# Mask and identity constants staged as fp32 in scratch memory and cast to bf16 on chip by GpSimd

A Trainium2 kernel in raw Bass, reviewed for correctness before it was run.

## The reference

~~~python
import jax, jax.numpy as jnp
from jax import lax
import numpy as np
D_MODEL = 1024
BATCH = 1
SEQ = 256
DEPTH = 2
GRID_W = 64
CTX_LEN = 256
N_MIXERS = 2
N_SSD_LAYERS = (DEPTH + 1) // 2
N_ATTN_LAYERS = DEPTH // 2
EPS = 1e-6
SSM_EXPAND = 2
D_INNER = SSM_EXPAND * D_MODEL
SSM_HEADDIM = 64
SSM_HEADS = D_INNER // SSM_HEADDIM
SSM_STATE = 128
SSM_GROUPS = 4
SSM_HPG = SSM_HEADS // SSM_GROUPS
SSM_CONV = 5
SSM_CHUNK = 128
GN = SSM_GROUPS * SSM_STATE
CONV_DIM = D_INNER + 2 * GN
D_IN_PROJ = 2 * D_INNER + 2 * GN + 2 * SSM_HEADS
HEAD_DIM = 64
N_Q_HEADS = D_MODEL // HEAD_DIM
N_KV_HEADS = 4
GQA_GROUP = N_Q_HEADS // N_KV_HEADS
WINDOW = 128
ATTN_BLOCK = 128
ROPE_BASE = 10000.0
ROPE_PAIRS = HEAD_DIM // 4
QKV_DIM = (N_Q_HEADS + 2 * N_KV_HEADS) * HEAD_DIM
N_EXPERTS = 16
N_EXPERT_GROUPS = 4
EXPERTS_PER_GROUP = N_EXPERTS // N_EXPERT_GROUPS
TOPK_GROUPS = 1
TOP_K = 2
D_EXPERT = 512
D_SHARED = 512
kernel_name = 'hybrid_ssd_swa_moe_dit_prefix'
def rmsnorm(x, w):
    xf = x.astype(jnp.float32)
    y = xf * lax.rsqrt(jnp.mean(xf * xf, axis=-1, keepdims=True) + EPS)
    return y.astype(x.dtype) * w
def modulate(x, shift, scale):
    return x * (1 + scale) + shift
def axial_rope_tables(rows):
    row = jnp.repeat(jnp.arange(rows), GRID_W)
    col = jnp.tile(jnp.arange(GRID_W), rows)
    inv_freq = ROPE_BASE ** (-jnp.arange(ROPE_PAIRS, dtype=jnp.float32) / ROPE_PAIRS)
    ang = jnp.stack([row, col], axis=-1).astype(jnp.float32)[:, :, None] * inv_freq
    return jnp.cos(ang), jnp.sin(ang)
def axial_rope(x, cos, sin):
    lead = x.shape[:-1]
    xr = x.reshape(lead + (2, 2, ROPE_PAIRS))
    bshape = (1, x.shape[1]) + (1,) * (x.ndim - 3) + (2, ROPE_PAIRS)
    c = cos.reshape(bshape).astype(x.dtype)
    s = sin.reshape(bshape).astype(x.dtype)
    x1, x2 = xr[..., 0, :], xr[..., 1, :]
    out = jnp.stack([x1 * c - x2 * s, x2 * c + x1 * s], axis=-2)
    return out.reshape(x.shape)
def centred_dwconv(u, w, b):
    pad = (SSM_CONV - 1) // 2
    y = lax.conv_general_dilated(u, w[:, None, :].astype(u.dtype), window_strides=(1,),
                                 padding=[(pad, pad)], dimension_numbers=('NWC', 'WIO', 'NWC'),
                                 feature_group_count=u.shape[-1])
    return y + b
def ssd_chunked_scan(xs, dt, a_neg, bm, cm, h0, need_y):
    f32 = jnp.float32
    bsz, L = xs.shape[0], xs.shape[1]
    nc = L // SSM_CHUNK
    x_c = xs.astype(f32).reshape(bsz, nc, SSM_CHUNK, SSM_GROUPS, SSM_HPG, SSM_HEADDIM)
    dt_c = dt.astype(f32).reshape(bsz, nc, SSM_CHUNK, SSM_GROUPS, SSM_HPG)
    b_c = bm.astype(f32).reshape(bsz, nc, SSM_CHUNK, SSM_GROUPS, SSM_STATE)
    c_c = cm.astype(f32).reshape(bsz, nc, SSM_CHUNK, SSM_GROUPS, SSM_STATE)
    cum = jnp.cumsum(dt_c * a_neg.astype(f32).reshape(SSM_GROUPS, SSM_HPG), axis=2)
    dtx = dt_c[..., None] * x_c
    decay_end = jnp.exp(cum[:, :, -1:] - cum)
    states = jnp.einsum('bcjgn,bcjgh,bcjghp->bcghpn', b_c, decay_end, dtx)
    chunk_decay = jnp.exp(cum[:, :, -1])
    def step(h, inp):
        st, dec = inp
        return h * dec[..., None, None] + st, h
    final, h_prev = lax.scan(step, h0.astype(f32),
                             (jnp.moveaxis(states, 1, 0), jnp.moveaxis(chunk_decay, 1, 0)))
    if not need_y:
        return None, final
    h_prev = jnp.moveaxis(h_prev, 0, 1)
    idx = jnp.arange(SSM_CHUNK)
    causal = (idx[:, None] >= idx[None, :])[None, None, :, :, None, None]
    seg = cum[:, :, :, None] - cum[:, :, None, :]
    decay_in = jnp.exp(jnp.where(causal, seg, -jnp.inf))
    cb = jnp.einsum('bcign,bcjgn->bcijg', c_c, b_c)
    y_diag = jnp.einsum('bcijg,bcijgh,bcjghp->bcighp', cb, decay_in, dtx)
    y_off = jnp.einsum('bcign,bcghpn,bcigh->bcighp', c_c, h_prev, jnp.exp(cum))
    y = (y_diag + y_off).reshape(bsz, L, SSM_HEADS, SSM_HEADDIM)
    return y.astype(xs.dtype), final
def ssd_mixer(h_lat, h_ctx, in_w, conv_w, conv_b, dt_bias, a_log, d_skip, norm_w, out_w, need_ctx_out):
    bsz = h_lat.shape[0]
    a_f = -jnp.exp(a_log[0])
    a_b = -jnp.exp(a_log[1])
    def project(h):
        L = h.shape[1]
        zxbcdt = h @ in_w
        z = zxbcdt[..., :D_INNER]
        xbc = jax.nn.silu(centred_dwconv(zxbcdt[..., D_INNER:D_INNER + CONV_DIM], conv_w, conv_b))
        dt_raw = zxbcdt[..., D_INNER + CONV_DIM:]
        xs = xbc[..., :D_INNER].reshape(bsz, L, SSM_HEADS, SSM_HEADDIM)
        bm = xbc[..., D_INNER:D_INNER + GN].reshape(bsz, L, SSM_GROUPS, SSM_STATE)
        cm = xbc[..., D_INNER + GN:].reshape(bsz, L, SSM_GROUPS, SSM_STATE)
        dt_f = jax.nn.softplus(dt_raw[..., :SSM_HEADS] + dt_bias[0])
        dt_b = jax.nn.softplus(dt_raw[..., SSM_HEADS:] + dt_bias[1])
        return z, xs, bm, cm, dt_f, dt_b
    def bidirectional(z, xs, bm, cm, dt_f, dt_b, h0_f, h0_b, need_y):
        L = xs.shape[1]
        y_f, fin_f = ssd_chunked_scan(xs, dt_f, a_f, bm, cm, h0_f, need_y)
        y_b, fin_b = ssd_chunked_scan(jnp.flip(xs, 1), jnp.flip(dt_b, 1), a_b,
                                      jnp.flip(bm, 1), jnp.flip(cm, 1), h0_b, need_y)
        if not need_y:
            return None, fin_f, fin_b
        y = y_f + jnp.flip(y_b, 1) + xs * d_skip[:, None]
        y = rmsnorm(y.reshape(bsz, L, D_INNER) * jax.nn.silu(z), norm_w)
        return y @ out_w, fin_f, fin_b
    zeros = jnp.zeros((bsz, SSM_GROUPS, SSM_HPG, SSM_HEADDIM, SSM_STATE), jnp.float32)
    out_c, fin_f, fin_b = bidirectional(*project(h_ctx), zeros, zeros, need_ctx_out)
    out_l, _, _ = bidirectional(*project(h_lat), fin_f, fin_b, True)
    return out_l, out_c
def attn_mixer(h_lat, h_ctx, qkv_w, sink, out_w, cos, sin, need_ctx_out):
    f32 = jnp.float32
    bsz, S = h_lat.shape[0], h_lat.shape[1]
    n_ctx = h_ctx.shape[1]
    nb = S // ATTN_BLOCK
    scale = HEAD_DIM ** -0.5
    qd = N_Q_HEADS * HEAD_DIM
    kd = N_KV_HEADS * HEAD_DIM
    def project(h):
        L = h.shape[1]
        qkv = h @ qkv_w
        q = qkv[..., :qd].reshape(bsz, L, N_KV_HEADS, GQA_GROUP, HEAD_DIM)
        k = qkv[..., qd:qd + kd].reshape(bsz, L, N_KV_HEADS, HEAD_DIM)
        v = qkv[..., qd + kd:].reshape(bsz, L, N_KV_HEADS, HEAD_DIM)
        return q, k, v
    q_c, k_c, v_c = project(h_ctx)
    q_l, k_l, v_l = project(h_lat)
    q_l = axial_rope(q_l, cos, sin)
    k_l = axial_rope(k_l, cos, sin)
    sink_b = sink.astype(f32).reshape(N_KV_HEADS, GQA_GROUP)[:, :, None, None]
    qb = q_l.reshape(bsz, nb, ATTN_BLOCK, N_KV_HEADS, GQA_GROUP, HEAD_DIM)
    pad = ((0, 0), (ATTN_BLOCK, ATTN_BLOCK), (0, 0), (0, 0))
    kp = jnp.pad(k_l, pad).reshape(bsz, nb + 2, ATTN_BLOCK, N_KV_HEADS, HEAD_DIM)
    vp = jnp.pad(v_l, pad).reshape(bsz, nb + 2, ATTN_BLOCK, N_KV_HEADS, HEAD_DIM)
    k_win = jnp.concatenate([kp[:, o:o + nb] for o in range(3)], axis=2)
    v_win = jnp.concatenate([vp[:, o:o + nb] for o in range(3)], axis=2)
    s_loc = jnp.einsum('bnqkgd,bnjkd->bnkgqj', qb, k_win).astype(f32) * scale
    s_ctx = jnp.einsum('bnqkgd,bckd->bnkgqc', qb, k_c).astype(f32) * scale
    blk = jnp.arange(nb)[:, None, None]
    qpos = blk * ATTN_BLOCK + jnp.arange(ATTN_BLOCK)[None, :, None]
    kpos = (blk - 1) * ATTN_BLOCK + jnp.arange(3 * ATTN_BLOCK)[None, None, :]
    valid = (jnp.abs(kpos - qpos) <= WINDOW) & (kpos >= 0) & (kpos < S)
    s_loc = jnp.where(valid[None, :, None, None], s_loc, -jnp.inf)
    sink_l = jnp.broadcast_to(sink_b, s_loc.shape[:-1] + (1,))
    p = jax.nn.softmax(jnp.concatenate([s_ctx, s_loc, sink_l], axis=-1), axis=-1).astype(v_l.dtype)
    p_ctx = p[..., :n_ctx]
    p_loc = p[..., n_ctx:n_ctx + 3 * ATTN_BLOCK]
    o = (jnp.einsum('bnkgqc,bckd->bnqkgd', p_ctx, v_c)
         + jnp.einsum('bnkgqj,bnjkd->bnqkgd', p_loc, v_win))
    out_l = o.reshape(bsz, S, qd) @ out_w
    out_c = None
    if need_ctx_out:
        s_cc = jnp.einsum('bqkgd,bckd->bkgqc', q_c, k_c).astype(f32) * scale
        sink_c = jnp.broadcast_to(sink_b, s_cc.shape[:-1] + (1,))
        p_c = jax.nn.softmax(jnp.concatenate([s_cc, sink_c], axis=-1), axis=-1)[..., :n_ctx]
        o_c = jnp.einsum('bkgqc,bckd->bqkgd', p_c.astype(v_c.dtype), v_c)
        out_c = o_c.reshape(bsz, n_ctx, qd) @ out_w
    return out_l, out_c
def swiglu(t, wg, wu, wd):
    return (jax.nn.silu(t @ wg) * (t @ wu)) @ wd
def grouped_moe(h, router_w, router_bias, w_gate, w_up, w_down, sh_gate, sh_up, sh_down):
    shp = h.shape
    t = h.reshape(-1, shp[-1])
    n_tok = t.shape[0]
    scores = jax.nn.sigmoid((t @ router_w).astype(jnp.float32))
    biased = (scores + router_bias.astype(jnp.float32)).reshape(n_tok, N_EXPERT_GROUPS, EXPERTS_PER_GROUP)
    group_score = lax.top_k(biased, TOP_K)[0].sum(-1)
    _, g_idx = lax.top_k(group_score, TOPK_GROUPS)
    g_mask = jax.nn.one_hot(g_idx, N_EXPERT_GROUPS, dtype=jnp.float32).sum(1) > 0
    cand = jnp.where(g_mask[:, :, None], biased, -jnp.inf).reshape(n_tok, N_EXPERTS)
    _, e_idx = lax.top_k(cand, TOP_K)
    w = jnp.take_along_axis(scores, e_idx, axis=-1)
    w = w / w.sum(-1, keepdims=True)
    combine = (jax.nn.one_hot(e_idx, N_EXPERTS, dtype=jnp.float32) * w[..., None]).sum(1).astype(t.dtype)
    out = swiglu(t, sh_gate, sh_up, sh_down)
    for e in range(N_EXPERTS):
        out = out + combine[:, e:e + 1] * swiglu(t, w_gate[e], w_up[e], w_down[e])
    return out.reshape(shp)
def setup_inputs(seed: int = 0) -> dict:
    key = jax.random.key(seed)
    ks = jax.random.split(key, 32)
    nrm = jax.random.normal
    D = D_MODEL
    dt0 = jnp.exp(jax.random.uniform(ks[10], (N_SSD_LAYERS, 2, SSM_HEADS),
                                     minval=np.log(1e-3), maxval=np.log(1e-1)))
    return {
        'x': nrm(ks[0], (BATCH, SEQ, D)),
        'c': nrm(ks[1], (BATCH, D)),
        'ctx': nrm(ks[2], (BATCH, CTX_LEN, D)),
        'c_ctx': nrm(ks[3], (D,)),
        'ada_w': nrm(ks[4], (DEPTH, D, 6 * D)) * (0.5 * D ** -0.5),
        'ada_b': nrm(ks[5], (DEPTH, 6 * D)) * 0.02,
        'norm1_w': 1.0 + 0.05 * nrm(ks[6], (DEPTH, D)),
        'norm2_w': 1.0 + 0.05 * nrm(ks[7], (DEPTH, D)),
        'ssd_in_w': nrm(ks[8], (N_SSD_LAYERS, D, D_IN_PROJ)) * D ** -0.5,
        'ssd_conv_w': nrm(ks[9], (N_SSD_LAYERS, SSM_CONV, CONV_DIM)) * SSM_CONV ** -0.5,
        'ssd_conv_b': nrm(ks[11], (N_SSD_LAYERS, CONV_DIM)) * 0.02,
        'ssd_dt_bias': dt0 + jnp.log(-jnp.expm1(-dt0)),
        'ssd_a_log': jnp.log(jax.random.uniform(ks[12], (N_SSD_LAYERS, 2, SSM_HEADS), minval=1.0, maxval=16.0)),
        'ssd_d': 1.0 + 0.1 * nrm(ks[13], (N_SSD_LAYERS, SSM_HEADS)),
        'ssd_norm_w': 1.0 + 0.05 * nrm(ks[14], (N_SSD_LAYERS, D_INNER)),
        'ssd_out_w': nrm(ks[15], (N_SSD_LAYERS, D_INNER, D)) * D_INNER ** -0.5,
        'attn_qkv_w': nrm(ks[16], (N_ATTN_LAYERS, D, QKV_DIM)) * D ** -0.5,
        'attn_sink': 0.5 * nrm(ks[17], (N_ATTN_LAYERS, N_Q_HEADS)),
        'attn_out_w': nrm(ks[18], (N_ATTN_LAYERS, N_Q_HEADS * HEAD_DIM, D)) * (N_Q_HEADS * HEAD_DIM) ** -0.5,
        'router_w': nrm(ks[19], (D, N_EXPERTS)) * D ** -0.5,
        'router_bias': 0.01 * nrm(ks[20], (N_EXPERTS,)),
        'moe_w_gate': nrm(ks[21], (DEPTH, N_EXPERTS, D, D_EXPERT)) * D ** -0.5,
        'moe_w_up': nrm(ks[22], (DEPTH, N_EXPERTS, D, D_EXPERT)) * D ** -0.5,
        'moe_w_down': nrm(ks[23], (DEPTH, N_EXPERTS, D_EXPERT, D)) * D_EXPERT ** -0.5,
        'shared_w_gate': nrm(ks[24], (DEPTH, D, D_SHARED)) * D ** -0.5,
        'shared_w_up': nrm(ks[25], (DEPTH, D, D_SHARED)) * D ** -0.5,
        'shared_w_down': nrm(ks[26], (DEPTH, D_SHARED, D)) * D_SHARED ** -0.5,
        'final_norm_w': 1.0 + 0.05 * nrm(ks[27], (D,)),
    }
def reference(x, c, ctx, c_ctx, ada_w, ada_b, norm1_w, norm2_w, ssd_in_w, ssd_conv_w, ssd_conv_b,
              ssd_dt_bias, ssd_a_log, ssd_d, ssd_norm_w, ssd_out_w, attn_qkv_w, attn_sink, attn_out_w,
              router_w, router_bias, moe_w_gate, moe_w_up, moe_w_down, shared_w_gate, shared_w_up,
              shared_w_down, final_norm_w):
    rows = x.shape[1] // GRID_W
    cos, sin = axial_rope_tables(rows)
    silu_c = jax.nn.silu(c)
    silu_cc = jax.nn.silu(c_ctx)
    h, hc = x, ctx
    for l in range(DEPTH):
        need_ctx_out = l < DEPTH - 1
        j = l // N_MIXERS
        sh1, sc1, g1, sh2, sc2, g2 = jnp.split((silu_c @ ada_w[l] + ada_b[l])[:, None, :], 6, axis=-1)
        csh1, csc1, cg1, csh2, csc2, cg2 = jnp.split(silu_cc @ ada_w[l] + ada_b[l], 6)
        a_l = modulate(rmsnorm(h, norm1_w[l]), sh1, sc1)
        a_c = modulate(rmsnorm(hc, norm1_w[l]), csh1, csc1)
        if l % N_MIXERS == 0:
            out_l, out_c = ssd_mixer(a_l, a_c, ssd_in_w[j], ssd_conv_w[j], ssd_conv_b[j], ssd_dt_bias[j],
                                     ssd_a_log[j], ssd_d[j], ssd_norm_w[j], ssd_out_w[j], need_ctx_out)
        else:
            out_l, out_c = attn_mixer(a_l, a_c, attn_qkv_w[j], attn_sink[j], attn_out_w[j], cos, sin, need_ctx_out)
        h = h + g1 * out_l
        m_l = modulate(rmsnorm(h, norm2_w[l]), sh2, sc2)
        h = h + g2 * grouped_moe(m_l, router_w, router_bias, moe_w_gate[l], moe_w_up[l], moe_w_down[l],
                                 shared_w_gate[l], shared_w_up[l], shared_w_down[l])
        if need_ctx_out:
            hc = hc + cg1 * out_c
            m_c = modulate(rmsnorm(hc, norm2_w[l]), csh2, csc2)
            hc = hc + cg2 * grouped_moe(m_c, router_w, router_bias, moe_w_gate[l], moe_w_up[l], moe_w_down[l],
                                        shared_w_gate[l], shared_w_up[l], shared_w_down[l])
    return rmsnorm(h, final_norm_w)
_drawn_inputs = setup_inputs
def setup_inputs(seed=0):
    import zlib
    import numpy as np
    out = dict(_drawn_inputs(seed))
    spreads = {}
    factors = {'ssd_conv_b': 3.089, 'attn_sink': 36.163}
    for name, (base, spread) in spreads.items():
        noise = np.random.default_rng([zlib.crc32(name.encode()), seed]).standard_normal(out[name].shape)
        drawn = base * np.exp(spread * noise) if base else spread * noise
        out[name] = __import__('jax').numpy.asarray(drawn.astype(out[name].dtype))
    for name, factor in factors.items():
        out[name] = (out[name] * factor).astype(out[name].dtype)
    return out
~~~

## The kernel before

This version passed the check below.

Parts that the change does not touch are left out, as marked.

~~~python
from contextlib import ExitStack
import numpy as np
import concourse.bass as bass
from concourse import mybir
F32 = mybir.dt.float32
BF16 = mybir.dt.bfloat16
ALU = mybir.AluOpType
ACT = mybir.ActivationFunctionType
AX = mybir.AxisListType
P = 128
D = 1024
KD = D // P
S = 256
T = 2 * S
NT = T // P
EPS = 1e-6
DI = 2048
KI = DI // P
NH = 32
HP = 64
NG = 4
HG = NH // NG
GW = HG * HP
NCONV = (DI + 2 * NG * P) // P
TAPS = 5
PADS = (TAPS - 1) // 2
SEG = S + 2 * PADS
QH = 16
KVH = 4
HD = 64
SCALE = HD ** -0.5
WINDOW = 128
GRID_W = 64
NE = 16
FE = 512
KF = FE // P
NEG = -1e30
SLOTS = 6
SLOT = 2048
UC = 256
ADA_U = 6 * D // UC
XBC0 = DI
TILE_ORDER = [2, 3, 0, 1]
def host_constants():
    import ml_dtypes
    k = np.arange(P)
    ident = np.eye(P, dtype=np.float32)
    tri_f = (k[:, None] <= k[None, :]).astype(np.float32)
    tri_b = (k[:, None] >= k[None, :]).astype(np.float32)
    rope_m = np.zeros((P, P), np.float32)
    pairs = HD // 4
    for m in range(P):
        base, half = m - (m % (2 * pairs)), (m // pairs) % 2
        p = m % pairs
        if half == 0:
            rope_m[base + pairs + p, m] = -1.0
        else:
            rope_m[base + p, m] = 1.0
    tok = np.arange(S)
    pos = np.stack([tok // GRID_W, tok % GRID_W], axis=0).astype(np.float32)
    inv = (np.float32(10000.0) ** (-np.arange(pairs, dtype=np.float32) / np.float32(pairs))).astype(np.float32)
    axis = (k % HD) // (2 * pairs)
    ang = (pos[axis] * inv[k % pairs][:, None]).astype(np.float32)
    c32 = np.concatenate([ident, tri_f, tri_b, rope_m, np.cos(ang), np.sin(ang)], axis=1).astype(np.float32)
    mask_f = np.where(k[None, :] >= k[:, None], 0.0, NEG)
    mask_b = np.where(k[None, :] <= k[:, None], 0.0, NEG)
    am = []
    for b in range(S // P):
        diff = np.abs(np.arange(S)[None, :] - (b * P + k)[:, None])
        am += [np.where(diff <= WINDOW, 0.0, NEG), np.zeros((P, S))]
    c16 = np.concatenate([ident, mask_f, mask_b] + am, axis=1).astype(ml_dtypes.bfloat16)
    erev = np.tile(np.concatenate([np.arange(NE, 0, -1), np.arange(4, 0, -1)]).astype(np.float32), (P, 1))
    return c32, c16, erev
class Unit:
    def __init__(self, index, parts, arrived):
        self.index, self.parts, self.slot, self.arrived = index, parts, index % SLOTS, arrived
def plan_units(kinds):
    counts = [0] * SLOTS
    units, index = {}, 0
    for name, n, parts in kinds:
        units[name] = []
        for _ in range(n):
            counts[index % SLOTS] += 16 * parts
            units[name].append(Unit(index, parts, counts[index % SLOTS]))
            index += 1
    return units
def build(nc, a, out):
    units = plan_units([("ada0", ADA_U, 1), ("xbc", NCONV // 2, 1), ("ada1", ADA_U, 1), ("z", DI // UC, 1),
                        ("out", KD, 1), ("moe0", (NE + 1) * 6, 1), ("q", 4, 1), ("k", 1, 1), ("v", 1, 1),
                        ("ao", D // UC, 1), ("moe1", (NE + 1) * 6, 1)])
    order = [(n, v) for n in ("ada0", "xbc", "ada1", "z", "out") for v in range(len(units[n]))]
    order1 = [(n, v) for n in ("q", "k", "v", "ao") for v in range(len(units[n]))]
    with ExitStack() as ctx:
        def sb(name, shape, dt=F32):
            return ctx.enter_context(nc.sbuf_tensor(name, shape, dt))
        def sem(name):
            return ctx.enter_context(nc.semaphore(name))
        ring = sb("ring", [P, SLOTS, SLOT])
        hT = sb("hT", [P, KD, T])
        aT = sb("aT", [P, KD, T])
        big = sb("big", [P, 8192])
        ssb = sb("ssb", [P, 10240])
        tmp = sb("tmp", [P, 8192])
        c32 = sb("c32", [P, 4 * P + 2 * S])
        c16 = sb("c16", [P, 3 * P + 2 * T], BF16)
        erev = sb("erev", [P, NE + 4])
        ones = sb("ones", [P, P])
        mean = sb("mean", [P, P])
        par = sb("par", [P, 312])
        cs = sb("cs", [P, 2, KD])
        mod = sb("mod", [P, 2, 48, 2])
        amod = sb("amod", [P, 2, 2, KD, 2])
        rstd = sb("rstd", [P, T])
        rw = sb("rw", [P, KD, NE])
        rb = sb("rb", [P, NE])
        sink = sb("sink", [P, QH])
        comb = sb("comb", [P, NT, NE])
        dtb = sb("dtb", [P, 64])
        expa = sb("expa", [P, 64])
        dskip = sb("dskip", [P, NH])
        dt = sb("dt", [P, NT, 64])
        cum = sb("cum", [P, NT, 64])
        ncum = sb("ncum", [P, NT, 64])
        ecum = sb("ecum", [P, NT, 64])
        wdt = sb("wdt", [P, NT, 64])
        cdec = sb("cdec", [P, NT, 64])
        cumT = sb("cumT", [64, T])
        small = sb("small", [P, 16])
        ps = ctx.enter_context(nc.psum_tensor("ps", [P, 8, 512], F32))
        ident, tri_f, tri_b = c32[:, 0:P], c32[:, P:2 * P], c32[:, 2 * P:3 * P]
        rope_m, cosT, sinT = c32[:, 3 * P:4 * P], c32[:, 4 * P:4 * P + S], c32[:, 4 * P + S:4 * P + 2 * S]
        identb = c16[:, 0:P]
        dmask = [c16[:, P:2 * P], c16[:, 2 * P:3 * P]]
        amask = [c16[:, 3 * P + b * T:3 * P + (b + 1) * T] for b in range(2)]
        xtok = big[:, 0:4096].rearrange("p (t n) -> p t n", t=NT)
        xs = big[:, :].rearrange("p (t n) -> p t n", t=NT)
        BT = ssb[:, 0:2048].rearrange("p (g n) -> p g n", g=NG)
        CT = ssb[:, 2048:4096].rearrange("p (g n) -> p g n", g=NG)
        BK = ssb[:, 4096:6144].rearrange("p (t n) -> p t n", t=NT)
        E = ssb[:, 6144:10240].rearrange("p (b h i) -> p b h i", b=2, h=16)
        wdtw = ssb[:, 6144:6656].rearrange("p (k n) -> p k n", k=KD)
        sp = [ssb[:, 6656 + 256 * n:6912 + 256 * n] for n in range(8)]
        packs = tmp[:, 0:384].rearrange("p (i n) -> p i n", i=3)
        pre = [tmp[:, 520 * n:520 * n + 520].rearrange("p (s n) -> p s n", s=2) for n in range(3)]
        cacc = [tmp[:, 1560 + 512 * n:2072 + 512 * n] for n in range(2)]
        xsT = [tmp[:, 2584 + 512 * n:3096 + 512 * n] for n in range(2)]
        dtx = [[tmp[:, 1024 * b + 512 * d:1024 * b + 512 * d + 512] for d in range(2)] for b in range(2)]
        wx = [tmp[:, 2048 + 512 * n:2560 + 512 * n] for n in range(2)]
        H = [[tmp[:, 3072 + 512 * (3 * d + n):3584 + 512 * (3 * d + n)] for n in range(3)] for d in range(2)]
        yb = [tmp[:, 6144 + 512 * n:6656 + 512 * n] for n in range(2)]
        cbs = [tmp[:, 7168 + 512 * n:7680 + 512 * n] for n in range(2)]
        yT = ssb[:, 0:8192].rearrange("p (k n) -> p k n", k=KI)
        junk = ssb[:, 8192:10240]
        sz = [tmp[:, 512 * n:512 * n + 512] for n in range(2)]
        acc = big[:, 0:4096].rearrange("p (t n) -> p t n", t=NT)
        hid = big[:, 4096:6144].rearrange("p (k n) -> p k n", k=KF)
        sg = [big[:, 6144 + 512 * n:6656 + 512 * n] for n in range(2)]
        rt = [tmp[:, 64 * n:64 * n + 64] for n in range(16)]
        QT = big[:, 0:2048].rearrange("p (c n) -> p c n", c=8)
        KT = big[:, 2048:3072].rearrange("p (c n) -> p c n", c=2)
        V = big[:, 3072:4096].rearrange("p (t n) -> p t n", t=NT)
        O = big[:, 4096:6144].rearrange("p (b n) -> p b n", b=2)
        oT = big[:, 6144:8192].rearrange("p (k n) -> p k n", k=8)
        rq = [ssb[:, 512 * n:512 * n + 512] for n in range(2)]
        pr = [ssb[:, 1024 + 512 * n:1536 + 512 * n] for n in range(2)]
        prT = [ssb[:, 2048 + 512 * n:2560 + 512 * n] for n in range(2)]
        KX = ssb[:, 5120:6144].rearrange("p (c n) -> p c n", c=2)
        rmx = ssb[:, 3072:3104]
        mxa = ssb[:, 3104:3136]
        nmx = ssb[:, 3136:3168]
        den = ssb[:, 3168:3200]
        esk = ssb[:, 3200:3232]
        rden = ssb[:, 3232:3264]
        fnw = ssb[:, 4096:5120]
        fin = ssb[:, 6144:8192].rearrange("p (t n) -> p t n", t=2)
        fsq = ssb[:, 8192:9216]
        n_consts, n_packs, n_x, n_bc = 3, 9, 2, 5
        s_const, s_pack, s_x, s_bc = sem("consts_in"), sem("packs_in"), sem("x_in"), sem("rows_in")
        s_set = sem("memsets")
        s_w = [sem(f"unit_in{n}") for n in range(SLOTS)]
        s_pkT, s_par, s_cs = sem("packs_turned"), sem("params_ready"), sem("silu_c")
        s_xT, s_hd, s_ha = sem("x_turned"), sem("hT_by_dve"), sem("hT_by_act")
        s_ada, s_mod = sem("ada_units"), sem("mod_ready")
        s_sq, s_ms, s_rv, s_rs, s_nx, s_a = (sem("squares"), sem("mean_square"), sem("recip_ms"), sem("rstd_ready"),
                                             sem("normed"), sem("modulated"))
        s_ip, s_pre, s_conv, s_sil = sem("in_proj"), sem("conv_input"), sem("conv_done"), sem("conv_silu")
        s_tr, s_trev = sem("xbc_turned"), sem("xbc_tokens")
        s_dt, s_sp, s_dA, s_cum, s_cumv, s_exps = (sem("dt_raw"), sem("softplus_steps"), sem("dA_ready"),
                                                   sem("cum_ready"), sem("cum_copied"), sem("decays"))
        s_spe = sem("softplus_exp")
        s_wdt, s_cT, s_cTv = sem("wdt_ready"), sem("cum_turned"), sem("cumT_ready")
        s_v = sem("dve_chain")
# ... lines 193 to 209 left out
        s_es0, s_esk, s_o, s_ot, s_otv, s_ao = sem("sink_minus_max"), sem("sink_exp"), sem("o_ready"), sem("o_turned"), sem("oT_ready"), sem("attn_out")
        s_ft, s_fc, s_fs, s_fr, s_fq, s_fo, s_fw, s_fin = (sem("final_turned"), sem("final_copied"), sem("final_square"),
                                                     sem("final_recip"), sem("final_rstd"), sem("final_ready"),
                                                     sem("final_w_in"), sem("out_written"))
        NOUT = [2 * NT, NT]
        TOK = [T, S]
        GU0 = [0, (NE + 1) * KF]
        Y0 = [0, (NE + 1) * NOUT[0]]
        def unit_free(name, v):
            return {"ada0": (s_ada, v + 1), "ada1": (s_ada, ADA_U + v + 1), "xbc": (s_ip, 2 * (v + 1)),
                    "z": (s_z, 2 * (v + 1)), "out": (s_op, v + 1), "q": (s_q, v + 1), "k": (s_kv, 1),
                    "v": (s_kv, 3), "ao": (s_ao, 2 * (v + 1))}[name]
        def expert_free(l, n, j):
            e = (NE + 1) * l + n
            if j in (0, 2):
                return s_gf, 2 * e + 1 + j // 2
            if j in (1, 3):
                return s_gu, GU0[l] + KF * n + j + 1
            if j == 4:
                return s_y4, e + 1
            return s_yn4, Y0[l] + NOUT[l] * (n + 1)
        def cols(w, c0, width):
            return w[:, c0:c0 + width].rearrange("(k p) n -> p k n", p=P)
        def unit_source(name, v):
            if name in ("ada0", "ada1"):
                return cols(a["ada_w"][int(name[3])], v * UC, UC)
            if name == "xbc":
                c0 = XBC0 + DI + v * UC if v < 4 else XBC0 + (v - 4) * UC
                return cols(a["ssd_in_w"][0], c0, UC)
            if name == "z":
                return cols(a["ssd_in_w"][0], v * UC, UC)
            if name == "out":
                return cols(a["ssd_out_w"][0], v * P, P)
            if name == "q":
                return cols(a["attn_qkv_w"][0], v * UC, UC)
            if name == "k":
                return cols(a["attn_qkv_w"][0], QH * HD, UC)
            if name == "v":
                return cols(a["attn_qkv_w"][0], QH * HD + KVH * HD, UC)
            if name == "ao":
                return cols(a["attn_out_w"][0], v * UC, UC)
        def slot(u, k=KD):
            return ring[:, u.slot, :].rearrange("p (k n) -> p k n", k=k)
        def arrived(eng, u, n=0):
            eng.wait_ge(s_w[u.slot], u.arrived + n * 16)
        block = ctx.enter_context(nc.Block())
        @block.sync
        def _(sp_):
            sp_.dma_start(c32[:, :], a["c32"]).then_inc(s_const, 16)
            sp_.dma_start(c16[:, :], a["c16"]).then_inc(s_const, 16)
            sp_.dma_start(erev[:, :], a["erev"]).then_inc(s_const, 16)
            packed = [(0, 0, a["ssd_conv_w"][0].rearrange("t (c p) -> (t c) p", p=P)),
                      (0, 120, a["final_norm_w"].rearrange("(c p) -> c p", p=P)),
                      (1, 0, a["ada_b"].rearrange("l (c p) -> (l c) p", p=P)),
                      (1, 96, a["norm1_w"].rearrange("l (c p) -> (l c) p", p=P)),
                      (1, 112, a["norm2_w"].rearrange("l (c p) -> (l c) p", p=P)),
                      (2, 0, a["ssd_norm_w"].rearrange("l (c p) -> (l c) p", p=P)),
                      (2, 16, a["ssd_conv_b"].rearrange("l (c p) -> (l c) p", p=P)),
                      (2, 40, a["c"].rearrange("l (c p) -> (l c) p", p=P)),
                      (2, 48, a["c_ctx"].rearrange("(c p) -> c p", p=P))]
            for i, r, src in packed:
                sp_.dma_start(packs[r:r + src.shape[0], i, :], src).then_inc(s_pack, 16)
            sp_.dma_start(xtok[:, 0:2, :], a["x"][0].rearrange("(t p) n -> p t n", p=P)).then_inc(s_x, 16)
            sp_.dma_start(xtok[:, 2:4, :], a["ctx"][0].rearrange("(t p) n -> p t n", p=P)).then_inc(s_x, 16)
            events = []
            def load(name, v):
                u = units[name][v]
                if u.index >= SLOTS:
                    s, n = events[u.index - SLOTS]
                    sp_.wait_ge(s, n)
                sp_.dma_start(slot(u, KI if name == "out" else KD), unit_source(name, v)).then_inc(s_w[u.slot], 16)
                events.append(unit_free(name, v))
            def expert_units(l, n, gate, up, down):
                for j in range(6):
                    u = units[f"moe{l}"][j]
                    if not isinstance(n, int):
                        s, c = expert_free(l, n - 1, j)
                        sp_.wait_ge(s, c)
                    else:
                        s, c = events[u.index - SLOTS]
                        sp_.wait_ge(s, c)
                    h = j // 2
                    if j < 4:
                        src = (gate, up)[j % 2][:, h * UC:(h + 1) * UC].rearrange("(k p) n -> p k n", p=P)
                        dst = slot(u)
                    else:
                        src = down[(j - 4) * 2 * P:(j - 3) * 2 * P, :].rearrange("(k p) n -> p k n", p=P)
                        dst = slot(u, 2)
                    sp_.dma_start(dst, src).then_inc(s_w[u.slot], 16)
            def moe(l):
                expert_units(l, 0, a["shared_w_gate"][l], a["shared_w_up"][l], a["shared_w_down"][l])
                with sp_.Fori(0, NE) as e:
                    one = bass.ds(e, 1)
                    expert_units(l, e + 1, a["moe_w_gate"][l, one].rearrange("o k n -> (o k) n"),
                                 a["moe_w_up"][l, one].rearrange("o k n -> (o k) n"),
                                 a["moe_w_down"][l, one].rearrange("o k n -> (o k) n"))
                for n in range(NE + 1):
                    events.extend(expert_free(l, n, j) for j in range(6))
            for name, v in order:
                load(name, v)
            moe(0)
            for name, v in order1:
                load(name, v)
            moe(1)
            for t in range(2):
                sp_.wait_ge(s_fo, t + 1)
                sp_.dma_start(out[0, t * P:(t + 1) * P, :], fin[:, t, :]).then_inc(s_fin, 16)
            sp_.wait_ge(s_fin, 32)
        @block.gpsimd
        def _(pool):
            pool.memset(ones[:, :], 1.0).then_inc(s_set, 1)
            pool.memset(mean[:, :], 1.0 / D).then_inc(s_set, 1)
            pool.wait_ge(s_pkT, 1)
            for n in range(3):
                pool.memset(pre[n][:, :, 0:PADS], 0.0).then_inc(s_set, 1)
                pool.memset(pre[n][:, :, PADS + S:SEG], 0.0).then_inc(s_set, 1)
            def heads(v, col):
                return v[:, col:col + HG].unsqueeze(2).to_broadcast([P, HG, HP])
            def per_head(v):
                return v.rearrange("p (h n) -> p h n", h=HG)
            pool.wait_ge(s_trev, 20)
            pool.wait_ge(s_wdt, 1)
            for g in range(NG):
                cg = slice(g * GW, (g + 1) * GW)
                for q, (d, t) in enumerate([(0, 2), (1, 3), (0, 3), (1, 2), (0, 0), (1, 1)]):
                    n = 6 * g + q
                    if n >= 2:
                        pool.wait_ge(s_b4, 7 * ((n - 2) // 6) + (n - 2) % 6 + 2)
                    pool.tensor_tensor(per_head(wx[n % 2]), per_head(xs[:, t, cg]), heads(wdt[:, t, :], d * NH + g * HG),
                                       ALU.mult).then_inc(s_wx, 1)
                for i, t in enumerate(TILE_ORDER):
                    s = 4 * g + i
                    if s >= 2:
                        pool.wait_ge(s_Y, s - 1)
                    for d in range(2):
                        pool.tensor_tensor(per_head(dtx[s % 2][d]), per_head(xs[:, t, cg]),
                                           heads(dt[:, t, :], d * NH + g * HG), ALU.mult).then_inc(s_dtx, 1)
                    pool.wait_ge(s_dtx, 2 * s + 2)
                    pool.tensor_tensor(per_head(xs[:, t, cg]), per_head(xs[:, t, cg]), heads(dskip[:, :], g * HG),
                                       ALU.mult).then_inc(s_pl, 1)
                    pool.wait_ge(s_pl, s + 1)
                    pool.wait_ge(s_yo, s + 1)
                    pool.tensor_tensor(xs[:, t, cg], xs[:, t, cg], yb[s % 2], ALU.add).then_inc(s_y, 1)
        @block.scalar
        def _(act):
            act.dma_start(wdtw, a["ssd_in_w"][0][:, DI + NCONV * P:DI + NCONV * P + 64].rearrange("(k p) n -> p k n", p=P))\
                .then_inc(s_bc, 16)
            act.dma_start(rw[:, :, :], a["router_w"].rearrange("(k p) n -> p k n", p=P)).then_inc(s_bc, 16)
            rows = [(dtb[:, :], a["ssd_dt_bias"].rearrange("l d h -> (l d h)")),
                    (expa[:, :], a["ssd_a_log"].rearrange("l d h -> (l d h)")),
                    (dskip[:, :], a["ssd_d"].rearrange("l h -> (l h)")),
                    (rb[:, :], a["router_bias"]), (sink[:, :], a["attn_sink"].rearrange("l h -> (l h)"))]
            for dst, src in rows:
                act.dma_start(dst, src.partition_broadcast(P)).then_inc(s_bc, 16)
            act.wait_ge(s_par, 1)
            act.activation(cs[:, :, :], par[:, 296:312].rearrange("p (c k) -> p c k", c=2), ACT.Silu).then_inc(s_cs, 1)
            for k in range(1, KD, 2):
                act.wait_ge(s_xT, k + 1)
                act.copy(hT[:, k, :], ps[:, (k + 1) % 8, :]).then_inc(s_ha, 1)
            def norm_modulate(l, m, n, ready):
                i = 2 * l + m
                for k in range(KD):
                    ready(k)
                    act.activation(aT[:, k, 0:n], hT[:, k, 0:n], ACT.Square).then_inc(s_sq, 1)
                act.wait_ge(s_rv, i + 1)
                act.activation(rstd[:, 0:n], rstd[:, 0:n], ACT.Sqrt).then_inc(s_rs, 1)
                if i == 0:
                    act.wait_ge(s_mod, 3)
                elif l == 1 and m == 0:
                    act.wait_ge(s_mod, 6)
                for k in range(KD):
                    act.wait_ge(s_nx, KD * i + k + 1)
                    for q in range(n // S):
                        ins = act.activation(aT[:, k, q * S:(q + 1) * S], aT[:, k, q * S:(q + 1) * S], ACT.Identity,
                                             bias=mod[:, l, 24 * m + k, q:q + 1], scale=amod[:, l, m, k, q:q + 1])
                    ins.then_inc(s_a, 1)
            def ready0(k):
                if k % 2:
                    act.wait_ge(s_ha, k // 2 + 1)
                else:
                    act.wait_ge(s_hd, k // 2 + 1)
            norm_modulate(0, 0, T, ready0)
            act.wait_ge(s_sp, 2)
            act.activation(sp[1], sp[1], ACT.Exp, scale=-1.0).then_inc(s_spe, 1)
            act.wait_ge(s_bc, 16 * 7)
            act.activation(expa[:, :], expa[:, :], ACT.Exp).then_inc(s_spe, 1)
            def decays():
                act.wait_ge(s_cumv, 4)
                act.activation(ecum[:, :, :], cum[:, :, :], ACT.Exp).then_inc(s_exps, 1)
                act.activation(cdec[:, :, :], cdec[:, :, :], ACT.Exp).then_inc(s_exps, 1)
                act.activation(wdt[:, :, :], wdt[:, :, :], ACT.Exp).then_inc(s_exps, 1)
            def conv_in(i):
                act.wait_ge(s_ip, i + 1)
                if i >= 3:
                    act.wait_ge(s_conv, i - 2)
                else:
                    act.wait_ge(s_set, 8)
                act.copy(pre[i % 3][:, :, PADS:PADS + S], ps[:, i % 3, :].rearrange("p (s n) -> p s n", s=2))\
                    .then_inc(s_pre, 1)
            def conv_silu(i):
                act.wait_ge(s_conv, i + 1)
                if i < 4:
                    dst = BT[:, i, :]
                elif i < 8:
                    dst = CT[:, i - 4, :]
                else:
                    dst = xsT[i % 2]
                    if i >= 10:
                        act.wait_ge(s_tr, i - 5)
                act.activation(dst, cacc[i % 2], ACT.Silu).then_inc(s_sil, 1)
            def tokens(i):
                if 4 <= i < 8:
                    return
                j = i if i < 4 else i - 4
                act.wait_ge(s_tr, j + 1)
                src = ps[:, 3 + j % 2, :].rearrange("p (t n) -> p t n", t=NT)
                dst = BK[:, :, i * P:(i + 1) * P] if i < 4 else xs[:, :, (i - 8) * P:(i - 7) * P]
                act.copy(dst, src).then_inc(s_trev, 1)
            for i in range(NCONV + 3):
                if i < NCONV:
                    conv_in(i)
                if 0 <= i - 1 < NCONV:
                    conv_silu(i - 1)
                if 0 <= i - 3 < NCONV:
                    tokens(i - 3)
            decays()
            for s in range(4 * NG):
                g, t = s // 4, TILE_ORDER[s % 4]
                if s >= 2:
                    act.wait_ge(s_Y, s - 1)
                for q in range(4):
                    act.wait_ge(s_R, 4 * s + q + 1)
                    for j in range(4):
                        h = 4 * q + j
                        col = (h // HG) * NH + g * HG + h % HG
                        ins = act.activation(E[:, s % 2, h, :], ps[:, q, j * P:(j + 1) * P], ACT.Exp,
                                             bias=ncum[:, t, col:col + 1])
                    ins.then_inc(s_E, 1)
            for b in range(16):
                act.wait_ge(s_z, b + 1)
                if b >= 2:
                    act.wait_ge(s_zy, b - 1)
                act.activation(sz[b % 2], ps[:, b % 4, :], ACT.Silu).then_inc(s_sz, 1)
            act.wait_ge(s_zy, 16)
            for t in range(NT):
                act.activation(junk, xs[:, t, :], ACT.Square, accum_out=small[:, t:t + 1]).then_inc(s_ss, 1)
# ... lines 456 to 519 left out
        def _(pe):
            pe.wait_ge(s_const, 16 * n_consts)
            pe.wait_ge(s_pack, 16 * n_packs)
            for i, rows in enumerate((P, P, 56)):
                ins = pe.transpose(ps[:, 0, i * P:i * P + rows], packs[0:rows, i, :], ident[0:rows, 0:rows])
            ins.then_inc(s_pkT, 1)
            pe.wait_ge(s_x, 32)
            for k in range(KD):
                if k == 7:
                    pe.wait_ge(s_par, 1)
                for t in range(NT):
                    ins = pe.transpose(ps[:, (k + 1) % 8, t * P:(t + 1) * P], xtok[:, t, k * P:(k + 1) * P], ident)
                ins.then_inc(s_xT, 1)
            def ada(l, bank):
# ... lines 534 to 542 left out
            def mean_square(i, n, bank):
# ... lines 544 to 546 left out
                ins.then_inc(s_ms, 1)
            pe.wait_ge(s_set, 2)
            pe.wait_ge(s_hd, 4)
            pe.wait_ge(s_ha, 4)
# ... lines 551 to 560 left out
            def turn_chunk(i):
# ... lines 562 to 568 left out
                for t in range(NT):
                    ins = pe.transpose(ps[:, 3 + j % 2, t * P:(t + 1) * P], src[:, t * P:(t + 1) * P], ident)
                ins.then_inc(s_tr, 1)
            for i in range(NCONV + 2):
# ... lines 573 to 593 left out
                if i == 10:
                    pe.wait_ge(s_cumv, 1)
                    for t in range(NT):
                        ins = pe.transpose(ps[0:64, 5, t * P:(t + 1) * P], cum[:, t, :], ident)
                    ins.then_inc(s_cT, 1)
            pe.wait_ge(s_pre, NCONV)
            ada(1, 0)
            def cb(g):
                if g:
                    pe.wait_ge(s_b4v, 7 * g)
                else:
                    pe.wait_ge(s_trev, 20)
                for t in range(NT):
                    ins = pe.matmul(ps[:, 4, t * P:(t + 1) * P], BT[:, g, t * P:(t + 1) * P],
                                    CT[:, g, t * P:(t + 1) * P], start=True, stop=True)
                ins.then_inc(s_b4, 1)
            def states(g):
                for q, (d, t) in enumerate([(0, 2), (1, 3), (0, 3), (1, 2), (0, 0), (1, 1)]):
                    pe.wait_ge(s_b4v, 7 * g + q + 1)
                    pe.wait_ge(s_wx, 6 * g + q + 1)
                    pe.matmul(ps[:, 4, :], BK[:, t, g * P:(g + 1) * P], wx[q % 2], start=True, stop=True).then_inc(s_b4, 1)
            def cum_rows(s):
                g, t = s // 4, TILE_ORDER[s % 4]
                for q in range(4):
                    if s:
                        pe.wait_ge(s_E, 4 * (s - 1) + q + 1)
                    d = q // 2
                    bank = ps[:, q, :].rearrange("p (h i) -> p h i", h=4)
                    pe.matmul(bank, identb, dmask[d].unsqueeze(1).to_broadcast([P, 4, P]), start=True, stop=False,
                              skip_group_check=True)
                    for j in range(4):
                        h = 4 * q + j
                        col = d * NH + g * HG + h % HG
                        ins = pe.matmul(bank[:, j, :], ident[0:64, col:col + 1].to_broadcast([64, P]),
                                        cumT[:, t * P:(t + 1) * P], start=False, stop=(j == 3), skip_group_check=True)
                    ins.then_inc(s_R, 1)
            def y_off(s):
                g, t = s // 4, TILE_ORDER[s % 4]
                if s:
                    pe.wait_ge(s_yo, s)
                pe.wait_ge(s_b4v, 7 * g + 7)
                lhs = CT[:, g, t * P:(t + 1) * P]
                if t != 2:
                    ins = pe.matmul(ps[:, 6, :], lhs, H[0][{3: 0, 0: 1, 1: 2}[t]], start=True, stop=True)
                if t != 3:
                    ins = pe.matmul(ps[:, 7, :], lhs, H[1][{2: 0, 1: 1, 0: 2}[t]], start=True, stop=True)
                ins.then_inc(s_off, 1)
            def y_diag(s):
                pe.wait_ge(s_dtx, 2 * s + 2)
                pe.wait_ge(s_M, 2 * s + 2)
                for h in range(HG):
                    for d in range(2):
                        ins = pe.matmul(ps[:, 5, h * HP:(h + 1) * HP], E[:, s % 2, d * HG + h, :],
                                        dtx[s % 2][d][:, h * HP:(h + 1) * HP], start=(d == 0), stop=(d == 1))
                ins.then_inc(s_Y, 1)
            pe.wait_ge(s_mod, 4)
            pe.wait_ge(s_cTv, 1)
            pe.wait_ge(s_exps, 3)
            cb(0)
            states(0)
            cum_rows(0)
            for s in range(4 * NG):
                if s + 1 < 4 * NG:
                    cum_rows(s + 1)
                y_off(s)
                y_diag(s)
                if s % 4 == 3 and s // 4 + 1 < NG:
                    cb(s // 4 + 1)
                    states(s // 4 + 1)
            pe.wait_ge(s_E, 16 * NG)
            for b in range(16):
                u = units["z"][b // 2]
                arrived(pe, u)
                if b >= 4:
                    pe.wait_ge(s_sz, b - 3)
                w = slot(u)
                for i in range(2):
                    t = 2 * (b % 2) + i
                    for k in range(KD):
                        ins = pe.matmul(ps[:, b % 4, i * UC:(i + 1) * UC], aT[:, k, t * P:(t + 1) * P], w[:, k, :],
                                        start=(k == 0), stop=(k == KD - 1))
                ins.then_inc(s_z, 1)
            pe.wait_ge(s_yn, NT)
            for k in range(KI):
                if k >= 4:
                    if k % 2:
                        pe.wait_ge(s_yta, (k - 4) // 2 + 1)
                    else:
                        pe.wait_ge(s_ytd, (k - 4) // 2 + 1)
                for t in range(NT):
                    ins = pe.transpose(ps[:, 4 + k % 4, t * P:(t + 1) * P], xs[:, t, k * P:(k + 1) * P], ident)
                ins.then_inc(s_yt, 1)
            pe.wait_ge(s_sz, 16)
            for m in range(KD):
                u = units["out"][m]
                arrived(pe, u)
                if m >= 4:
                    pe.wait_ge(s_h1, m - 3)
                w = slot(u, KI)
                for k in range(KI):
                    if m == 0:
                        if k % 2:
                            pe.wait_ge(s_yta, k // 2 + 1)
                        else:
                            pe.wait_ge(s_ytd, k // 2 + 1)
                    ins = pe.matmul(ps[:, m % 4, :], w[:, k, :], yT[:, k, :], start=(k == 0), stop=(k == KI - 1))
                ins.then_inc(s_op, 1)
            def moe_pe(l):
# ... lines 702 to 751 left out
                for k in range(KD):
                    for t in range(nt):
                        ins = pe.transpose(ps[:, k, t * P:(t + 1) * P], acc[:, t, k * P:(k + 1) * P], ident)
                    ins.then_inc(s_mt, 1)
            pe.wait_ge(s_ytd, 8)
# ... lines 757 to 806 left out
            def turn_probs(n):
# ... lines 808 to 810 left out
                for j in range(NT):
                    ins = pe.transpose(ps[:, 2 + n % 2, j * P:(j + 1) * P], pr[n % 2][:, j * P:(j + 1) * P], ident)
                ins.then_inc(s_pt, 1)
            def pv(n):
# ... lines 815 to 829 left out
            for k in range(8):
                for t in range(2):
                    ins = pe.transpose(ps[:, k // 2, (k % 2) * S + t * P:(k % 2) * S + (t + 1) * P],
                                       O[:, t, k * P:(k + 1) * P], ident)
                if k % 2:
                    ins.then_inc(s_ot, 1)
# ... lines 836 to 851 left out
            for t in range(2):
                for c in range(2):
                    pe.wait_ge(s_h2, 2 * KD)
                    for k in range(4):
                        ins = pe.transpose(ps[:, 2 * t + c, k * P:(k + 1) * P], hT[:, 4 * c + k, t * P:(t + 1) * P], ident)
                    ins.then_inc(s_ft, 1)
        @block.vector
# ... lines 859 to 1146 left out
_INS = ["x", "c", "ctx", "c_ctx", "ada_w", "ada_b", "norm1_w", "norm2_w", "ssd_in_w", "ssd_conv_w", "ssd_conv_b",
# ... lines 1148 to 1150 left out
def kernel(**inputs):
    import concourse.bacc as bacc
    from concourse.bass_utils import run_bass_kernel_spmd
    nc = bacc.Bacc("TRN2", target_bir_lowering=False, num_devices=1)
    arrays = {n: np.ascontiguousarray(inputs[n]) for n in _INS}
    arrays["c32"], arrays["c16"], arrays["erev"] = host_constants()
    aps = {n: nc.dram_tensor(f"in_{n}", v.shape, mybir.dt.from_np(v.dtype), kind="ExternalInput").ap()
           for n, v in arrays.items()}
    out = nc.dram_tensor("out", (1, S, D), F32, kind="ExternalOutput").ap()
# ... lines 1160 to 1163 left out
~~~

## The change

The bf16 constant block (identity, two scan masks, attention masks) is now built on the host as fp32, so the host code no longer needs a bf16 numpy type. The sync queue loads it into a window of the scratch tensor `tmp`, and GpSimd casts it into the resident bf16 tile `c16` with one copy. The copy adds one increment to the memset semaphore. The wait that protects the reused scratch is raised to the new total, and a new wait for that total protects the first use of the constants.

~~~diff
--- before.py
+++ after.py
@@ -41,9 +41,8 @@
 ADA_U = 6 * D // UC
 XBC0 = DI
 TILE_ORDER = [2, 3, 0, 1]
 def host_constants():
-    import ml_dtypes
     k = np.arange(P)
     ident = np.eye(P, dtype=np.float32)
     tri_f = (k[:, None] <= k[None, :]).astype(np.float32)
     tri_b = (k[:, None] >= k[None, :]).astype(np.float32)
@@ -67,9 +66,9 @@
     am = []
     for b in range(S // P):
         diff = np.abs(np.arange(S)[None, :] - (b * P + k)[:, None])
         am += [np.where(diff <= WINDOW, 0.0, NEG), np.zeros((P, S))]
-    c16 = np.concatenate([ident, mask_f, mask_b] + am, axis=1).astype(ml_dtypes.bfloat16)
+    c16 = np.concatenate([ident, mask_f, mask_b] + am, axis=1).astype(np.float32)
     erev = np.tile(np.concatenate([np.arange(NE, 0, -1), np.arange(4, 0, -1)]).astype(np.float32), (P, 1))
     return c32, c16, erev
 class Unit:
     def __init__(self, index, parts, arrived):
@@ -139,8 +138,9 @@
         BK = ssb[:, 4096:6144].rearrange("p (t n) -> p t n", t=NT)
         E = ssb[:, 6144:10240].rearrange("p (b h i) -> p b h i", b=2, h=16)
         wdtw = ssb[:, 6144:6656].rearrange("p (k n) -> p k n", k=KD)
         sp = [ssb[:, 6656 + 256 * n:6912 + 256 * n] for n in range(8)]
+        c16f = tmp[:, 512:512 + 3 * P + 2 * T]
         packs = tmp[:, 0:384].rearrange("p (i n) -> p i n", i=3)
         pre = [tmp[:, 520 * n:520 * n + 520].rearrange("p (s n) -> p s n", s=2) for n in range(3)]
         cacc = [tmp[:, 1560 + 512 * n:2072 + 512 * n] for n in range(2)]
         xsT = [tmp[:, 2584 + 512 * n:3096 + 512 * n] for n in range(2)]
@@ -255,9 +255,9 @@
         block = ctx.enter_context(nc.Block())
         @block.sync
         def _(sp_):
             sp_.dma_start(c32[:, :], a["c32"]).then_inc(s_const, 16)
-            sp_.dma_start(c16[:, :], a["c16"]).then_inc(s_const, 16)
+            sp_.dma_start(c16f, a["c16"]).then_inc(s_const, 16)
             sp_.dma_start(erev[:, :], a["erev"]).then_inc(s_const, 16)
             packed = [(0, 0, a["ssd_conv_w"][0].rearrange("t (c p) -> (t c) p", p=P)),
                       (0, 120, a["final_norm_w"].rearrange("(c p) -> c p", p=P)),
                       (1, 0, a["ada_b"].rearrange("l (c p) -> (l c) p", p=P)),
@@ -318,8 +318,10 @@
         @block.gpsimd
         def _(pool):
             pool.memset(ones[:, :], 1.0).then_inc(s_set, 1)
             pool.memset(mean[:, :], 1.0 / D).then_inc(s_set, 1)
+            pool.wait_ge(s_const, 16 * n_consts)
+            pool.tensor_copy(c16[:, :], c16f).then_inc(s_set, 1)
             pool.wait_ge(s_pkT, 1)
             for n in range(3):
                 pool.memset(pre[n][:, :, 0:PADS], 0.0).then_inc(s_set, 1)
                 pool.memset(pre[n][:, :, PADS + S:SEG], 0.0).then_inc(s_set, 1)
@@ -402,9 +404,9 @@
                 act.wait_ge(s_ip, i + 1)
                 if i >= 3:
                     act.wait_ge(s_conv, i - 2)
                 else:
-                    act.wait_ge(s_set, 8)
+                    act.wait_ge(s_set, 9)
                 act.copy(pre[i % 3][:, :, PADS:PADS + S], ps[:, i % 3, :].rearrange("p (s n) -> p s n", s=2))\
                     .then_inc(s_pre, 1)
             def conv_silu(i):
                 act.wait_ge(s_conv, i + 1)
@@ -645,8 +647,9 @@
                     for d in range(2):
                         ins = pe.matmul(ps[:, 5, h * HP:(h + 1) * HP], E[:, s % 2, d * HG + h, :],
                                         dtx[s % 2][d][:, h * HP:(h + 1) * HP], start=(d == 0), stop=(d == 1))
                 ins.then_inc(s_Y, 1)
+            pe.wait_ge(s_set, 9)
             pe.wait_ge(s_mod, 4)
             pe.wait_ge(s_cTv, 1)
             pe.wait_ge(s_exps, 3)
             cb(0)
~~~

## The check

The check is the build for the chip, then a run in the instruction-level simulator with its race detector on. The run must end, and the outputs must be finite and agree with the reference within bounds. The ways it can end:

A. it passes
B. a data race: two accesses to the same memory (SBUF, PSUM or DRAM) that nothing orders, a PSUM bank conflict among them
C. a semaphore race: a wait that different increments can meet, or an increment or clear that is not ordered with a wait and can change what the wait sees
D. deadlock or hang: instructions wait on each other for ever, whether the build finds the cycle, the simulator stops, or the run times out
E. NaN or inf turns up in an output or on the way
F. wrong values: finite, but they differ from the reference by more than the check allows
G. a read of memory that was never written or still holds another tile's data, or an access out of bounds
H. the build refuses the kernel: no space, an operand or instruction that the hardware rules do not allow, or a check of the builder such as low-precision accumulation
I. the chip stops the program with an error

## The review, before the run

**Shape, dtype and space.** `c16f = tmp[:, 512:512 + 3 * P + 2 * T]` covers columns 512 to 1920, which is 1408 columns. The host array has 384 + 2·(256+256) = 1408 columns, and `c16` is `[P, 1408]` bf16. The DMA moves fp32 to fp32, so it needs no cast and may stay on the sync queue. Nothing new is allocated. The fp32-to-bf16 cast happens in a GpSimd SBUF-to-SBUF copy and touches no PSUM. The values are 0, 1 and -1e30, so the masks stay finite and `ident` exact.

**DMA to copy.** Three DMAs each add 16 to `s_const`. GpSimd waits for `16 * n_consts` = 48, the full total, so all of `c16f` has landed before `pool.tensor_copy(c16[:, :], c16f)`. No column is left unwritten.

**Neighbours of the window in `tmp`.**
- `packs` is columns 0 to 384, disjoint from the window.
- `pre[0..2]` is 0 to 1560, so it overlaps from 512 on.
- `cacc[0]` is 1560 to 2072, so it overlaps up to 1920.
- `xsT` starts at 2584, clear of it.
- `dtx`, `H`, `sz` and `rt` belong to later phases.

**ScalarE writes into `pre`.** Chunks 0 to 2 wait for `s_set` 9. The increments are ones, mean, copy and six pad memsets: 2 + 1 + 6 = 9. Reaching 9 therefore includes the copy. Chunks 3 and up follow on the same engine behind `s_conv`.

**DVE writes into `cacc`.** The convolution body is not shown, but it consumes `pre` after `s_pre`. That semaphore is raised only after ScalarE passed `s_set` 9, so the copy's read is over. No named view in the window suggests an earlier DVE use.

**GpSimd pad memsets after the copy.** This place deserves the least trust. The memsets write columns 518–519, 520–521, 778–781, 1038–1041 and so on up to 1558–1559, all inside what the copy reads. Between them stands only `pool.wait_ge(s_pkT, 1)`, and PE raises that without depending on the copy. The order is GpSimd program order alone.

It is a write after a read on the same 128 partitions. The Trainium skill's GPSIMD Engine Reference says each core serves its own 16 partitions and starts the next instruction after finishing its share of the last. The stale-data hazard it describes needs a different core's partitions, which is not the case here.

GpSimd does wait on `s_dtx` before the in-place `xs` multiply, so some doubt stays.

**Readers of `c16`.** `cum_rows` on PE reads `identb` and `dmask`. `pe.wait_ge(s_set, 9)` stands before `cb(0)`, `states(0)` and `cum_rows(0)`. The attention masks are used later, behind that wait in PE order or downstream of PE. Earlier visible PE transposes use the fp32 `ident` from `c32`, still covered by PE's own `s_const` wait. An early bf16 use in the omitted PE lines is unlikely, since convolution input, dt and cumulative sums are fp32 work.

**Semaphore counts.** PE's early `pe.wait_ge(s_set, 2)` still means ones and mean, because the copy is third on the same engine. Later increments could already overtake that wait in the old version, so the pattern is not new. The other visible wait moved from 8 to 9. An unchanged 8 in omitted DVE code would still be covered through `s_pre`.

**Deadlock.** The new GpSimd wait depends only on the first three unconditional DMAs. PE raises `s_pkT` before it waits on `s_set`. PE's wait for 9 comes after the convolution loop, which already needed 9 through ScalarE. There is no cycle.

**Numerics.** The same bf16 constants reach the same matmuls, so the result should be unchanged.

Chances: A 86%, B 7%, C 1%, D 1%, E 1%, F 1%, G 1%, H 2%, I 0%.

Forecast: A

## The result

The version failed with a data race.

~~~text
RaceCondition: Single-core race (core 0)
WRITE(tmp) without proper synchronization with prior op READ(tmp) which is Pool instruction #7, but this WRITE is only synchronized with Pool instructions through #4.
Prior Instruction I-368 :  PL TensorCopy wait:S[consts_in]>=48 out=[dt.bfloat16@c16_set:[[1408, 128], [1, 1408]]] in=[dt.float32@tmp_set+512:[[8192, 128], [1, 1408]]]  update:S[memsets]++1
Current Instruction I-371 :  PL Memset out=[dt.float32@tmp_set+258:[[8192, 128], [260, 2], [1, 2]]] mode=Const constant=0  update:S[memsets]++1
~~~

## The repair

A later version passed the same check. Against the failing version:

~~~diff
--- before.py
+++ after.py
@@ -133,19 +133,19 @@
         amask = [c16[:, 3 * P + b * T:3 * P + (b + 1) * T] for b in range(2)]
         xtok = big[:, 0:4096].rearrange("p (t n) -> p t n", t=NT)
         xs = big[:, :].rearrange("p (t n) -> p t n", t=NT)
         BT = ssb[:, 0:2048].rearrange("p (g n) -> p g n", g=NG)
         CT = ssb[:, 2048:4096].rearrange("p (g n) -> p g n", g=NG)
         BK = ssb[:, 4096:6144].rearrange("p (t n) -> p t n", t=NT)
         E = ssb[:, 6144:10240].rearrange("p (b h i) -> p b h i", b=2, h=16)
         wdtw = ssb[:, 6144:6656].rearrange("p (k n) -> p k n", k=KD)
         sp = [ssb[:, 6656 + 256 * n:6912 + 256 * n] for n in range(8)]
-        c16f = tmp[:, 512:512 + 3 * P + 2 * T]
+        c16f = tmp[:, 4096:4096 + 3 * P + 2 * T]
         packs = tmp[:, 0:384].rearrange("p (i n) -> p i n", i=3)
         pre = [tmp[:, 520 * n:520 * n + 520].rearrange("p (s n) -> p s n", s=2) for n in range(3)]
         cacc = [tmp[:, 1560 + 512 * n:2072 + 512 * n] for n in range(2)]
         xsT = [tmp[:, 2584 + 512 * n:3096 + 512 * n] for n in range(2)]
         dtx = [[tmp[:, 1024 * b + 512 * d:1024 * b + 512 * d + 512] for d in range(2)] for b in range(2)]
         wx = [tmp[:, 2048 + 512 * n:2560 + 512 * n] for n in range(2)]
         H = [[tmp[:, 3072 + 512 * (3 * d + n):3584 + 512 * (3 * d + n)] for n in range(3)] for d in range(2)]
         yb = [tmp[:, 6144 + 512 * n:6656 + 512 * n] for n in range(2)]
         cbs = [tmp[:, 7168 + 512 * n:7680 + 512 * n] for n in range(2)]
~~~

## Why

**The fault.** The new staging window shares bytes with the convolution padding, and GpSimd goes from reading the one to writing the other with no wait on its own copy. The order in its stream is:

1. `pool.tensor_copy(c16[:, :], c16f).then_inc(s_set, 1)` reads `tmp` columns 512 to 1919.
2. `pool.wait_ge(s_pkT, 1)`.
3. Six memsets write the pads of `pre[0]` to `pre[2]`.

**Which memset collides first.** `pre[0]` holds two segments of 260 columns, at 0 and 260. Its first memset writes columns 0–1 and 260–261, below the window.

Its second, `pool.memset(pre[n][:, :, PADS + S:SEG], 0.0)`, writes 258–259 and 518–519, and 518–519 lie inside the window. The message shows this shape: `tmp_set+258:[[8192, 128], [260, 2], [1, 2]]` against a read of `tmp_set+512` with 1408 elements. The memsets of `pre[1]` and `pre[2]` also overlap, so five of the six do.

**Why nothing orders the pair.** The wait between them is on `s_pkT`. PE raises it after the pack transposes, having waited only for `s_const` and `s_pack`. The chain from the DMAs through PE to GpSimd does not pass through the copy. The copy's completion is published on `s_set`, and GpSimd never waits on `s_set`. What remains is program order on one engine, and the checker does not accept that here: the write "is only synchronized with Pool instructions through #4", while the read is #7. How the tool numbers Pool instructions is not settled by the message.

Before the change the pads needed no such wait. `s_pkT` ordered them after PE's reads of `packs`, and no GpSimd instruction read those columns first.

**The repair.** Its one changed line is `c16f = tmp[:, 4096:4096 + 3 * P + 2 * T]`. The window becomes columns 4096 to 5503. `pre` ends at 1560, `cacc` at 2584 and `xsT` at 3608, so neither the pads nor any of these convolution buffers touches it. The reported pair no longer shares a byte, which is a cure and not a silenced message.

The new window lies over `H[0][2]`, `H[1][0]` and part of `H[1][1]`. The states these hold come from PE's `states`, which follows `pe.wait_ge(s_set, 9)`. A count of 9 includes the copy, so a writer of `H` that follows PE's results comes after the copy's read. The lines that write `H` are left out. That they are ordered this way rests on the later version passing the check.

The other edits of the change have nothing to do with the reported pair. The move from 8 to 9 on ScalarE and the new wait on PE order the copy against other engines, and the repair keeps both.

**Another cure, not run.** Keep the old window and put `pool.wait_ge(s_set, 3)` before the pad loop. At that point only the two memsets and the copy can have raised `s_set`, so 3 means that the copy has completed.

## On a chip

Harm on a chip is not shown, and the checker may be the only objector: the Trainium skill's GPSIMD Engine Reference says a core starts the next instruction once it has finished its share of the last, and copy and memset here use the same 128 partitions, hence the same cores. That page states its hazard for reads of partitions that another core wrote and does not promise an order for this write after a read. If a pad write did get ahead, zeros would enter `c16`, first in columns 6 and 7 of `identb` (518 and 519 minus 512).

## The review in hindsight

The review found the exact pair, listed columns 518–519 among the overlaps, and said that "The order is GpSimd program order alone." It then forecast A, with 7% on B.

The step that went wrong is letting this sentence settle the matter: "The stale-data hazard it describes needs a different core's partitions, which is not the case here." As a reading of the page it is right, but it argues about whether a chip would go wrong, while the check includes a race detector that asks for an ordering edge. It was assumed, on thin support, that the detector counts GpSimd program order as such an edge.

A precedent stood in the same GpSimd block. The `dtx` products read `xs`, and `pool.wait_ge(s_dtx, 2 * s + 2)` stands before the multiply that overwrites `xs`. That is a write after a read on this very engine, ordered by a wait on the engine's own semaphore. The review mentioned this line and left it as "some doubt". Weighed as the code's own convention, it showed that the new copy lacked its wait.

## What to carry to other kernels

When a change stages data in shared scratch, list every later writer of those columns, including those on the engine that reads the staging area. In raw code with explicit semaphores, a GpSimd write over bytes that an earlier GpSimd instruction reads needs a wait or an explicit drain that covers that reader: the detector in this run did not take program order for it. A wait on another engine's semaphore helps only if the increment it waits for comes after the reader's completion, directly or through a chain of waits. Moving the staging area to other columns is another way; check there that each later writer is ordered after the reader, and that earlier users of those columns are done before the staging load writes them.
